# A change to a kernel

A Trainium2 kernel in raw Bass. Each change is traced through the code before it is run; then its result is given, and at the end why.

## The inputs

From the reference program:

~~~python
D_MODEL = 1024
BATCH = 1
SEQ = 256
DEPTH = 2
MIX_WIDTH = D_MODEL
HEAD_DIM = 64
ATTN_WIDTH = D_MODEL // 2
N_Q_HEADS = ATTN_WIDTH // HEAD_DIM
N_KV_HEADS = N_Q_HEADS // 4
KV_WIDTH = N_KV_HEADS * HEAD_DIM
WINDOW = 128
BLOCK = 128
ROPE_THETA = 500000.0
ROPE_DIM = HEAD_DIM // 4
CONV_WIDTH = D_MODEL // 4
CONV_K = 3
POOL_WIDTH = D_MODEL // 4
POOL_WINDOWS = (2, 4, 8, 16)
POOL_GROUP = POOL_WIDTH // len(POOL_WINDOWS)
IN_WIDTH = ATTN_WIDTH + 2 * KV_WIDTH + 3 * CONV_WIDTH + POOL_WIDTH
IN_SPLITS = (ATTN_WIDTH,
             ATTN_WIDTH + KV_WIDTH,
             ATTN_WIDTH + 2 * KV_WIDTH,
             ATTN_WIDTH + 2 * KV_WIDTH + CONV_WIDTH,
             ATTN_WIDTH + 2 * KV_WIDTH + 2 * CONV_WIDTH,
             ATTN_WIDTH + 2 * KV_WIDTH + 3 * CONV_WIDTH)
PEER_HEADS = 8
PEER_NKEYS = 128
PEER_EXPERTS = PEER_NKEYS * PEER_NKEYS
PEER_QDIM = 256
PEER_TOPK = 16
PEER_CHUNK = 128
EPS = 1e-6
MASK_VALUE = -1e30
N_A_LAYERS = DEPTH // 2
D_FF = 2816
def setup_inputs(seed=0):
    out = dict(first_inputs(seed))
    for name, value in second_inputs(seed + 1).items():
        if name != "x":
            out[name + "_2"] = value
    return out
def setup_inputs(seed=0):
    import zlib
    import numpy as np
    out = dict(_drawn_inputs(seed))
    spreads = {}
    factors = {'norm1_g': 2.974,
     'norm2_g': 22.135,
     'q_norm_g': 8.0,
     'k_norm_g': 8.0,
     'attn_sink': 8.0,
     'rg_b_a_2': 64.0,
     'rg_b_x_2': 53.217,
     'pool_scale': 3.328,
     'ffn1_pre_g_2': 7.647,
     'ffn1_post_g_2': 8.0,
     'mix_pre_g_2': 4.591,
     'mix_post_g_2': 5.218,
     'ffn2_pre_g_2': 7.686,
     'ffn2_post_g_2': 8.0,
     'rg_conv_b_2': 2.679,
     'kv_norm_g_2': 6.375}
    for name, (base, spread) in spreads.items():
        noise = np.random.default_rng([zlib.crc32(name.encode()), seed]).standard_normal(out[name].shape)
        drawn = base * np.exp(spread * noise) if base else spread * noise
        out[name] = __import__('jax').numpy.asarray(drawn.astype(out[name].dtype))
    for name, factor in factors.items():
        out[name] = (out[name] * factor).astype(out[name].dtype)
    return out
~~~

## The kernel

This version passes the check below. Parts that the changes do not touch are left out, as marked.

~~~python
from contextlib import ExitStack
import numpy as np
import concourse.bass as bass
from concourse import mybir
ALU = mybir.AluOpType
ACT = mybir.ActivationFunctionType
F32 = mybir.dt.float32
F32R = mybir.dt.float32r
I32 = mybir.dt.int32
U32 = mybir.dt.uint32
AX_X = mybir.AxisListType.X
P = 128
SEQ = 256
D = 1024
KC = D // P
TILES = SEQ // P
DEPTH = 2
EPS = 1e-6
MASKED = -1e30
LEAST = -3.0e38
HEAD = 64
Q_HEADS = 8
KV_HEADS = 2
GROUP = Q_HEADS // KV_HEADS
ROPE = HEAD // 4
ROPE_THETA = 500000.0
WINDOWS = (2, 4, 8, 16)
PAD = WINDOWS[-1]
PADDED = SEQ + 2 * PAD
ATTN_W = Q_HEADS * HEAD
KV_W = KV_HEADS * HEAD
EXPERT_HEADS = 8
KEYS = 128
EXPERTS = KEYS * KEYS
TOPK = 16
UNITS = TILES * EXPERT_HEADS
U_SLOTS = 8
V_SLOTS = 16
GRP = 8
D_FF = 2816
FF_CHUNKS = D_FF // P
D_RNN = 1344
RC = 112
R_CHUNKS = D_RNN // RC
LRU = 84
SUPER = 4
CONV_K = 4
HEADS2 = 16
SLOTS = 4
SLOT = 4096
N = 512
def program(nc, A, out):
    with ExitStack() as ctx:
        def sb(name, shape, dt=F32):
            return ctx.enter_context(nc.sbuf_tensor(name, shape, dt))
        def sem(name):
            return ctx.enter_context(nc.semaphore(name))
        ps = ctx.enter_context(nc.psum_tensor("ps", [P, 8, N], F32))
        WORK = 4
# ... lines 60 to 63 left out
        gain_pre = sb("gain_pre", [P, D])
        gain_post = sb("gain_post", [P, D])
# ... lines 66 to 70 left out
        eps = sb("eps", [P, 1])
# ... lines 72 to 95 left out
        root_table = sb("root_table", [P, 1])
        rstd = sb("rstd", [P, TILES])
# ... lines 98 to 133 left out
        ARENA = 21824
        AT_HT = SLOTS * SLOT
        AT_ARENA = AT_HT + KC * SEQ
        def overlay(name, at, shape, dt=F32):
            with ExitStack() as scope:
                if at:
                    scope.enter_context(nc.sbuf_tensor("below_" + name, [P, at], F32))
                return scope.enter_context(nc.sbuf_tensor(name, shape, dt))
# ... lines 142 to 147 left out
            def __init__(self, start=0):
                self.at = start
            def __call__(self, size, pattern=None, **kw):
                part = arena[:, self.at:self.at + size]
                self.at += size
                assert self.at <= ARENA, self.at
                return part.rearrange(pattern, **kw) if pattern else part
# ... lines 155 to 158 left out
        QK = Q_HEADS + KV_HEADS
# ... lines 160 to 173 left out
        ROPE_N = 4 * TILES * QK * ROPE // 2
# ... lines 175 to 184 left out
        AT_QUERY_LO = c2.at
# ... lines 186 to 189 left out
        ADA_N = 384
        ADA_TURNS = 6 * D // (SLOTS * ADA_N)
        BLK = 256
        ROWS = KC * BLK // D
        ada_hi = [overlay(f"ada_hi{u}", AT_ARENA + ARENA - (SLOTS - (u + 1) % SLOTS) * KC * ADA_N, [P, KC * ADA_N], F32R) for u in range(SLOTS)]
        IN_HI = ARENA - SLOTS * KC * BLK
        in_hi = [overlay(f"in_hi{u}", AT_ARENA + IN_HI + u * KC * BLK, [P, KC * BLK], F32R) for u in range(SLOTS)]
        U_AT = c2.at - U_SLOTS * D
# ... lines 198 to 200 left out
        STAYS = 2 * TILES * D + 2 * SEQ
        FF_SLOT = 2 * KC * P + D
        AT_FF = STAYS + KC * SEQ
        AT_W = AT_FF + 6 * SEQ
# ... lines 205 to 221 left out
        RNN_IN = KC * 2 * RC
# ... lines 223 to 252 left out
        slot_free = [sem(f"slot_free{i}") for i in range(SLOTS)]
        pre_in, pre_free = sem("pre_in"), sem("pre_free")
        post_in, post_free = sem("post_in"), sem("post_free")
        pe_params, dve_params, params_free = sem("pe_params"), sem("dve_params"), sem("params_free")
        bias_in = sem("bias_in")
# ... lines 258 to 265 left out
        qk_ready = sem("qk_ready")
        head_sq_ready, head_rms_ready = sem("head_sq_ready"), sem("head_rms_ready")
        zc_ready = sem("zc_ready")
        qk_done = sem("qk_done")
        qk_turned = sem("qk_turned")
        qkT_ready = sem("qkT_ready")
        scores_done = sem("scores_done")
        scores_ready = sem("scores_ready")
        probs_ready = sem("probs_ready")
        sums_ready = sem("sums_ready")
        p_turned, pT_ready = sem("p_turned"), sem("pT_ready")
        pv_done, attn_done = sem("pv_done"), sem("attn_done")
        pooled_ready, pool_done = sem("pooled_ready"), sem("pool_done")
        attn_turned, mixT_ready = sem("attn_turned"), sem("mixT_ready")
        rows_done = sem("rows_done")
        rms2_ready = sem("rms2_ready")
        key_s_ready = sem("key_s_ready")
        expert_ready = sem("expert_ready")
        top_ready, gate_ready = sem("top_ready"), sem("gate_ready")
        u_in = [sem(f"u_in{i}") for i in range(U_SLOTS)]
        u_free = sem("u_free")
        v_in = [sem(f"v_in{i}") for i in range(V_SLOTS)]
        v_free = sem("v_free")
        queries_ready, experts_open = sem("queries_ready"), sem("experts_open")
        dots_ready, acts_ready = sem("dots_ready"), sem("acts_ready")
        diag_ready, diag_free = sem("diag_ready"), sem("diag_free")
        y_ready, acc_read = sem("y_ready"), sem("acc_read")
        ff0_over, ff2_over = sem("ff0_over"), sem("ff2_over")
        hT_split = sem("hT_split")
        w_hi_ready, w_split = sem("w_hi_ready"), sem("w_split")
        gu_done, silu_ready, ff_ready = sem("gu_done"), sem("silu_ready"), sem("ff_ready")
# ... lines 297 to 308 left out
        out_stored = sem("out_stored")
        act_steps, dve_steps, pool_steps = sem("act_steps"), sem("dve_steps"), sem("pool_steps")
        def fan(eng, s):
            eng.drain().then_inc(s, 1)
        class Count:
            def __init__(self):
                self.value = 0
            def next(self):
                self.value += 1
                return self.value
            def reset(self):
                value, self.value = self.value, 0
                assert value
                return value
        FF_NAMES = [("ffn1", 0), ("ffn2", 0), ("ffn1", 1), ("ffn2", 1)]
# ... lines 324 to 329 left out
        PEEL = FF_CHUNKS % SLOTS
        TURNS = FF_CHUNKS // SLOTS
        IN_CUT = [0, BLK, ATTN_W, ATTN_W + KV_W] + [ATTN_W + 2 * KV_W + BLK * u for u in range(5)]
        def query_job(head, c):
            return c if head == 0 else 3 * head - 1 + c
        def key_job(head):
            return 3 * head + 4 if head < EXPERT_HEADS - 1 else 3 * EXPERT_HEADS - 1
        def attention_units(second):
            return [(t, list(range(GROUP * g, GROUP * g + GROUP)))
                    for t in range(TILES) for g in range((HEADS2 if second else Q_HEADS) // GROUP)]
        block = ctx.enter_context(nc.Block())
        @block.sync
        def _(sp):
            sp.dma_start(c_rows[:], A["c"].rearrange("o (k p) -> (o k) p", p=P)).then_inc(c_loaded, 16)
            sp.dma_start(pos_i[:], A["positions"].rearrange("o (t p) -> (o t) p", p=P)).then_inc(pos_loaded, 16)
            def load(n, parts, given=slot_in):
                sp.wait_ge(slot_free[n % SLOTS], 1)
                sp.sem_inc(slot_free[n % SLOTS], -1)
                for off, rows, k, m, src in parts:
                    sp.dma_start(ring[0:rows, n % SLOTS, off:off + k * m].rearrange("p (k m) -> p k m", k=k), src).then_inc(given[n % SLOTS], 16)
            with sp.Fori(0, DEPTH) as l:
                def of(name):
                    return A[name][bass.ds(l, 1)].rearrange("o a b -> (o a) b")
                sp.wait_ge(params_free, 1)
                sp.sem_inc(params_free, -1)
                sp.dma_start(mix_rows[0:6, :], A["conv_w"][bass.ds(l, 1)].rearrange("o k (c p) -> (o k c) p", p=P)).then_inc(pe_params, 16)
                sp.dma_start(mix_rows[6:8, :], A["pool_scale"][bass.ds(l, 1)].rearrange("o (c p) -> (o c) p", p=P)).then_inc(pe_params, 16)
                sp.dma_start(keys_raw[:], A["peer_keys"][bass.ds(l, 1)].rearrange("o s k d -> k (o s) d")).then_inc(pe_params, 16)
                groups = A["pool_w"][bass.ds(l, 1)].rearrange("o (c s) i e -> s i (o c) e", s=2)
                for s in range(2):
                    sp.dma_start(pool_w[HEAD * s:HEAD * s + HEAD, :, HEAD * s:HEAD * s + HEAD], groups[s]).then_inc(pe_params, 16)
                for part in range(2):
                    sp.dma_start(ada_bias[4 * part:4 * part + 4],
                                 A["b_ada"][bass.ds(l, 1)].rearrange("o (h i u n) -> h (o u) i n", h=2, u=4, n=ADA_N)[part]).then_inc(bias_in, 16)
                w_ada = of("w_ada").rearrange("(k p) n -> p k n", p=P)
                for part in range(2):
                    with sp.Fori(0, ADA_TURNS // 2) as i:
                        for u in range(4):
                            load(u, [(0, P, KC, ADA_N, w_ada[:, :, bass.ds(i * (4 * ADA_N) + (part * 3 * D + u * ADA_N), ADA_N)])])
                    name, gain, given, free = (("norm1_g", gain_pre, pre_in, pre_free), ("norm2_g", gain_post, post_in, post_free))[part]
                    sp.wait_ge(free, 1)
                    sp.sem_inc(free, -1)
                    sp.dma_start(gain[:], A[name][bass.ds(l, 1)].to_broadcast([P, D])).then_inc(given, 16)
                sp.dma_start(qk_gain[:, 0:Q_HEADS, :], A["q_norm_g"][bass.ds(l, 1)].unsqueeze(1).to_broadcast([P, Q_HEADS, HEAD])).then_inc(dve_params, 16)
                sp.dma_start(qk_gain[:, Q_HEADS:QK, :], A["k_norm_g"][bass.ds(l, 1)].unsqueeze(1).to_broadcast([P, KV_HEADS, HEAD])).then_inc(dve_params, 16)
                sp.dma_start(sink[:], A["attn_sink"][bass.ds(l, 1)].to_broadcast([P, Q_HEADS])).then_inc(dve_params, 16)
                w_in = of("w_in").rearrange("(k p) n -> p k n", p=P)
                for u in range(8):
                    load(u, [(0, P, KC, IN_CUT[u + 1] - IN_CUT[u], w_in[:, :, IN_CUT[u]:IN_CUT[u + 1]])])
                w_out = of("w_out").rearrange("(k p) n -> p k n", p=P)
                for u in range(4):
                    load(u, [(0, P, 2, D, w_out[:, 2 * u:2 * u + 2, :])], plain_in)
                w_q = of("peer_wq").rearrange("(k p) n -> p k n", p=P)
                for u in range(8):
                    load(u, [(0, P, KC, BLK, w_q[:, :, u * BLK:(u + 1) * BLK])])
            def gain(name, layer, pre):
                src = A[name][layer:layer + 1, :] if layer is not None else A[name].unsqueeze(0)
                sp.wait_ge(pre_free if pre else post_free, 1)
                sp.sem_inc(pre_free if pre else post_free, -1)
                sp.dma_start((gain_pre if pre else gain_post)[:], src.to_broadcast([P, D])).then_inc(pre_in if pre else post_in, 16)
            def feed_forward(f):
                name, layer = FF_NAMES[f]
                w_g = A[name + "_w_gate_2"][layer].rearrange("(k p) n -> p k n", p=P)
                w_u = A[name + "_w_up_2"][layer].rearrange("(k p) n -> p k n", p=P)
                w_d = A[name + "_w_down_2"][layer].rearrange("(j p) n -> p j n", p=P)
                gain(name + "_pre_g_2", layer, True)
                def chunk(n, j):
                    load(n, [(0, P, KC, P, w_g[:, :, bass.ds(j * P, P)]),
                             (KC * P, P, KC, P, w_u[:, :, bass.ds(j * P, P)]),
                             (2 * KC * P, P, 1, D, w_d[:, bass.ds(j, 1), :])])
                n0 = first[f"ff{f}"]
                for j in range(PEEL):
                    chunk(n0 + j, j)
                with sp.Fori(0, TURNS) as i:
                    for u in range(SLOTS):
                        chunk(n0 + PEEL + u, i * SLOTS + (PEEL + u))
                gain(name + "_post_g_2", layer, False)
            feed_forward(0)
            rows = [("rg_conv_w_2", 0, CONV_K), ("rg_conv_b_2", 4, 1), ("rg_b_a_2", 5, 1), ("rg_b_x_2", 6, 1), ("rg_lambda_2", 7, 1)]
            for name, row, count in rows:
                src = A[name][0] if count > 1 else A[name]
                sp.dma_start(rnn_rows[row * R_CHUNKS:(row + count) * R_CHUNKS, :], src.rearrange("k (c p) -> (k c) p", p=RC)).then_inc(rnn_rows_in, 16)
            gain("mix_pre_g_2", 0, True)
            w = A["rg_w_in_2"][0].rearrange("(k p) n -> p k n", p=P)
            for u in range(R_CHUNKS):
                at = (u + R_CHUNKS // 2) % R_CHUNKS * 2 * RC
                load(first["rnn_in"] + u, [(0, P, KC, 2 * RC, w[:, :, at:at + 2 * RC])])
            gain("mix_post_g_2", 0, False)
            w = A["rg_w_out_2"][0].rearrange("(c p) n -> p c n", p=RC)
            for u in range(R_CHUNKS):
                load(first["rnn_out"] + u, [(0, RC, 1, D, w[:, u:u + 1, :])])
            feed_forward(1)
            sp.dma_start(wf[:], A["w_fgate_2"].rearrange("(k p) n -> p k n", p=P)).then_inc(wf_in, 16)
# ... lines 423 to 442 left out
        def _(pool):
# ... lines 444 to 455 left out
            for i in range(ROPE // 2):
                g.memset(inv_freq[:, i:i + 1], float(ROPE_THETA ** (-2.0 * i / ROPE))).then_inc(const_steps, 1)
                pool.wait_ge(const_steps, build.next())
            g.memset(eps[:], EPS).then_inc(const_steps, 1)
            pool.wait_ge(const_steps, build.next())
            g.memset(pool_w[:], 0.0).then_inc(const_steps, 1)
# ... lines 462 to 494 left out
            with pool.Fori(0, DEPTH) as l:
# ... lines 496 to 532 left out
                def u_row(p, k):
                    pool.wait_ge(u_free, 1)
                    pool.sem_inc(u_free, -1)
                    g.indirect_dma_start(u_ring[:, k % U_SLOTS, :], None, A["peer_u"],
                                         bass.IndirectOffsetOnAxis(expert[:, p, k:k + 1], 0)).then_inc(u_in[k % U_SLOTS], 16)
                def v_row(p, k):
                    pool.wait_ge(v_free, 1)
                    pool.sem_inc(v_free, -1)
                    g.indirect_dma_start(v_ring[:, k, :], None, A["peer_v"],
                                         bass.IndirectOffsetOnAxis(expert[:, p, k:k + 1], 0)).then_inc(v_in[k], 16)
                def unit_rows(p, first_half):
                    for half in range(first_half, TOPK // GRP):
                        for j in range(GRP):
                            u_row(p, half * GRP + j)
                        for j in range(GRP):
                            v_row(p, half * GRP + j)
# ... lines 549 to 594 left out
        def _(act):
# ... lines 596 to 601 left out
            a.activation(c_act[:], ps[:, 0, 0:KC], ACT.Silu).then_inc(c_act_ready, 1)
            def mean_square(source, t, give):
                a.activation(junk, source, ACT.Square, accum_out=mean_sq[:, t:t + 1]).then_inc(act_steps, 1)
                act.wait_ge(act_steps, steps.next())
                a.activation(rms[:, t:t + 1], mean_sq[:, t:t + 1], ACT.Sqrt, bias=eps[:], scale=1.0 / D).then_inc(give, 1)
            def norm_x():
                for t in range(TILES):
                    act.wait_ge(x_ready, 1)
                    act.sem_inc(x_ready, -1)
                    mean_square(x[:, t, :], t, rms_ready)
                act.sem_inc(act_steps, -steps.reset())
            def acc_rows(t):
                return ps[:, 2 * t:2 * t + 2, :].rearrange("p b n -> p (b n)")
            def norm_acc(last):
                a.activation(root_table[:], eps[:], ACT.Sqrt).then_inc(act_steps, 1)
                act.wait_ge(act_steps, steps.next())
                for t in range(TILES):
                    act.wait_ge(rows_done, 1)
                    act.sem_inc(rows_done, -1)
                    if t == TILES - 1:
                        act.sem_inc(slot_free[last % SLOTS], 1)
                    mean_square(acc_rows(t), t, rms2_ready)
                act.sem_inc(act_steps, -steps.reset())
            def evacuate_hT_tile(t, target, banks):
                for half in range(2):
                    act.wait_ge(hT_turned, 1)
                    act.sem_inc(hT_turned, -1)
                    a.activation(target[:, 4 * half:4 * half + 4, t * P:(t + 1) * P],
                                 ps[:, banks + 2 * t + half, :].rearrange("p (k t) -> p k t", t=P), ACT.Copy).then_inc(hT_ready, 1)
            def evacuate_hT(target):
                for t in range(TILES):
                    evacuate_hT_tile(t, target, WORK)
            def high(n, hi, width, dmas=1):
                slot = n % SLOTS
                act.wait_ge(slot_in[slot], dmas * 16)
                act.sem_inc(slot_in[slot], -dmas * 16)
                a.activation(hi[slot][:, 0:width], ring[:, slot, 0:width], ACT.Copy).then_inc(w_hi_ready, 1)
            def bank(j):
                return WORK + j % 4
# ... lines 641 to 665 left out
            with act.Fori(0, DEPTH) as l:
                for u in range(3):
                    high(u, ada_hi, KC * ADA_N)
                act.wait_ge(x_ready, TILES)
                act.wait_ge(params_turned, 1)
# ... lines 671 to 673 left out
                def mod_block(i, u):
                    act.wait_ge(job_done, 1)
                    act.sem_inc(job_done, -1)
                    act.sem_inc(slot_free[u], 1)
                    a.activation(mod.rearrange("p s d -> p (s d)")[:, bass.ds(i * (4 * ADA_N) + u * ADA_N, ADA_N)], ps[:, bank(u), 0:ADA_N],
                                 ACT.Copy).then_inc(job_taken, 1)
# ... lines 680 to 685 left out
                for n in range(2 * SLOTS):
# ... lines 687 to 696 left out
                    if n in (4, 5):
                        evacuate_hT_tile(n - 4, hT_hi, 0)
                act.sem_inc(act_steps, -steps.reset())
                fan(act, mod_ready)
                job = 0
                for b in range(8):
# ... lines 703 to 722 left out
                    if b == 3:
                        act.wait_ge(head_sq_ready, 1)
                        act.sem_inc(head_sq_ready, -1)
                        a.activation(head_rms[:], head_sq[:], ACT.Sqrt, bias=eps[:], scale=1.0 / HEAD).then_inc(head_rms_ready, 1)
                fan(act, zc_ready)
                for t in range(TILES):
# ... lines 729 to 734 left out
                act.wait_ge(qk_turned, 1)
                act.sem_inc(qk_turned, -1)
                a.activation(kT, ps[:, WORK + 2, 0:SEQ], ACT.Copy).then_inc(qkT_ready, 1)
                softmax_exps(TILES * KV_HEADS, scores, True)
                act.wait_ge(pool_done, 1)
                act.sem_inc(pool_done, -1)
                for cc in range(2):
                    a.activation(mixT[:, 6 + cc, :], ps[:, WORK + 2, cc * SEQ:(cc + 1) * SEQ], ACT.Copy, scale=mix_cols[:, 6 + cc:7 + cc])
                for t in range(TILES):
                    act.wait_ge(attn_turned, 1)
                    act.sem_inc(attn_turned, -1)
                    a.activation(mixT[:, 0:4, t * P:(t + 1) * P], ps[:, WORK + t, :].rearrange("p (c t) -> p c t", t=P),
                                 ACT.Copy).then_inc(mixT_ready, 1)
                high(0, in_hi, KC * BLK)
                high(1, in_hi, KC * BLK)
                norm_x()
                evacuate_hT(hT_hi)
                def key_products(head):
                    act.wait_ge(job_done, 1)
                    act.sem_inc(job_done, -1)
                    a.activation(key_s.rearrange("p (t n) h k -> p t n (h k)", t=TILES)[:, :, head, :],
                                 ps[:, bank(key_job(head)), :].rearrange("p (t k) -> p t k", t=TILES),
                                 ACT.Copy).then_inc(job_taken, 1)
                    fan(act, key_s_ready)
                for head in range(EXPERT_HEADS):
                    for c in range(2):
                        act.wait_ge(job_done, 1)
                        act.sem_inc(job_done, -1)
                        if c == 1 and head < EXPERT_HEADS - SLOTS:
                            act.sem_inc(slot_free[head % SLOTS], 1)
                        if c == 1 and head >= EXPERT_HEADS - SLOTS:
# ... lines 766 to 775 left out
                def gate_exp(p):
                    act.wait_ge(top_ready, 1)
                    act.sem_inc(top_ready, -1)
                    a.activation(gate_e[:, p, :], top[:, p, :], ACT.Exp, bias=neg_top[:, p, :], accum_out=gate_sum[:, p, :]).then_inc(gate_ready, 1)
                def gelu(half):
                    act.wait_ge(dots_ready, 1)
                    act.sem_inc(dots_ready, -1)
                    a.activation(acts[:, half, :], dots[:, half, :], ACT.Gelu).then_inc(acts_ready, 1)
                gate_exp(0)
                with act.Fori(0, UNITS // 2 - 1) as n2:
                    for p in range(2):
                        gelu(0)
# ... lines 788 to 794 left out
            def high_ff(n):
                high(n, w_hi_slots, FF_SLOT, 3)
            def high_block(n):
                high(n, w_hi_slots, KC * BLK)
            def high_rnn(n):
                slot = n % SLOTS
                act.wait_ge(slot_in[slot], 16)
                act.sem_inc(slot_in[slot], -16)
                rows, width = (P, RNN_IN) if n < first["rnn_out"] else (RC, D)
                a.activation(rnn_hi[0:rows, slot, 0:width], ring[0:rows, slot, 0:width], ACT.Copy).then_inc(w_hi_ready, 1)
            def feed_forward(f, ahead):
                n0 = first[f"ff{f}"]
                def silu(b):
                    act.wait_ge(gu_done, 1)
                    act.sem_inc(gu_done, -1)
                    a.activation(silu_g[:, b, :], ps[:, WORK + b, 0:SEQ], ACT.Silu).then_inc(silu_ready, 1)
# ... lines 811 to 835 left out
            def evacuate(j, dst, function, gate_half=False):
                nonlocal job
                act.wait_ge(job_done, 1)
                act.sem_inc(job_done, -1)
                block = first["rnn_in"] + j // 2 + (R_CHUNKS // 2 if gate_half else 0)
                if j % 2 == 1:
                    act.sem_inc(slot_free[block % SLOTS], 1)
                a.activation(dst, ps[0:RC, bank(job), 0:SEQ], function).then_inc(job_taken, 1)
                job += 1
                if j % 2 == 1:
                    high_rnn(block + 2)
            def inputs(s):
                for j in range(3 * s, 3 * s + 3):
                    evacuate(j, rec_in[:, j, CONV_K - 1:], ACT.Copy)
                fan(act, rec_in_ready)
            def gates(s):
# ... lines 852 to 858 left out
                fan(act, act_steps)
                act.wait_ge(act_steps, steps.next())
                for j in range(3 * s, 3 * s + 3):
                    ins = a.activation(decay_a[:, j, :], gate_r[:, j, :], ACT.Exp, scale=decay_neg[:, j:j + 1])
                ins.then_inc(act_steps, 1)
                act.wait_ge(act_steps, steps.next())
                for j in range(3 * s, 3 * s + 3):
                    ins = a.activation(gate_r[:, j, :], gate_r[:, j, :], ACT.Tanh, scale=decay_pos[:, j:j + 1])
                ins.then_inc(gates_ready, 1)
            def roots(s):
                act.wait_ge(root_in, 1)
                act.sem_inc(root_in, -1)
                part = gate_r[:, 3 * s:3 * s + 3, :]
                a.activation(part, part, ACT.Sqrt).then_inc(root_ready, 1)
            inputs(0)
            inputs(1)
# ... lines 875 to 891 left out
            fan(act, act_steps)
            act.wait_ge(act_steps, steps.next())
            for lo, hi in ((0, 3), (3, 6), (6, 8)):
                ins = a.activation(gate_g[:, lo:hi, :], gate_g[:, lo:hi, :], ACT.Gelu_apprx_tanh)
# ... lines 896 to 965 left out
        def _(pe):
# ... lines 967 to 978 left out
            def bank(j):
                return WORK + j % 4
            def turn_h_tile(t, banks):
                pe.wait_ge(h_ready, 1)
                pe.sem_inc(h_ready, -1)
                for half in range(2):
                    for k in range(4):
                        ins = nc.tensor.transpose(ps[:, banks + 2 * t + half, k * P:(k + 1) * P],
                                                  h[:, t, (4 * half + k) * P:(4 * half + k + 1) * P], ident[:])
                    ins.then_inc(hT_turned, 1)
            def turn_h():
                for t in range(TILES):
                    turn_h_tile(t, WORK)
            def weights(n):
                pe.wait_ge(plain_in[n % SLOTS], 16)
                pe.sem_inc(plain_in[n % SLOTS], -16)
                return ring[:, n % SLOTS, :]
            def three_passes(where, pairs):
                for k, (w_high, w_low, s_high, s_low) in enumerate(pairs):
                    mm(where, w_high, s_high, start=(k == 0), stop=False)
                    mm(where, w_high, s_low, start=False, stop=False)
                    ins = mm(where, w_low, s_high, start=False, stop=(k == len(pairs) - 1))
                return ins
            def split_weights(n, hi, width):
                pe.wait_ge(w_split, 1)
                pe.sem_inc(w_split, -1)
                return [part[:, 0:KC * width].rearrange("p (k n) -> p k n", k=KC) for part in (hi[n % SLOTS], ring_lo[:, n % SLOTS, :])]
            def channel_job(j, w, col, low):
                pe.wait_ge(job_taken, 1)
                pe.sem_inc(job_taken, -1)
                cols = slice(col, col + P)
                three_passes(ps[:, bank(j), 0:SEQ], [(w[0][:, k, cols], w[1][:, k, cols], hT_hi[:, k, :], low[:, k, :])
                                                     for k in range(KC)]).then_inc(job_done, 1)
            def token_job(j, w, width, t, low):
                pe.wait_ge(job_taken, 1)
                pe.sem_inc(job_taken, -1)
                tokens = slice(t * P, (t + 1) * P)
                three_passes(ps[:, bank(j), 0:width], [(hT_hi[:, k, tokens], low[:, k, tokens], w[0][:, k, :], w[1][:, k, :])
                                                       for k in range(KC)]).then_inc(job_done, 1)
            def accumulate_rows(parts, start, stop, n_slot=None):
                for t in range(TILES):
                    for i, (source, w) in enumerate(parts):
                        for c in range(2):
                            ins = mm(ps[:, 2 * t + c, :], source[:, t * P:(t + 1) * P], w[:, c * N:(c + 1) * N],
                                     start=start and i == 0, stop=stop and i == len(parts) - 1)
                    if stop:
                        ins.then_inc(rows_done, 1)
                return ins
            def row_product(n, count, sources, rows):
                per = len(sources) // count
                for u in range(count):
                    w = weights(n + u)[0:rows].rearrange("p (k n) -> p k n", n=D)
                    for k in range(per):
                        i = u * per + k
                        ins = accumulate_rows([(sources[i], w[:, k, :])], i == 0, i == len(sources) - 1)
                    if u < count - 1:
                        ins.then_inc(slot_free[(n + u) % SLOTS], 1)
            def attend(second):
                units = attention_units(second)
                keys_of, turned = (lambda i: kT2[:, i // 2, :], pT2) if second else (lambda i: kT, pT)
                S = scores2 if second else scores
                def score(u):
                    t, heads = units[u]
                    n = P * (t + 1) if second else SEQ
                    for i, head in enumerate(heads):
                        where = ps[:, WORK + 2 * (u % 2) + i // 2, (i % 2) * SEQ:(i % 2) * SEQ + n]
                        query = qTz2[:, head // GROUP, head % GROUP, :] if second else qTz[:, head, :]
                        ins = mm(where, query[:, t * P:(t + 1) * P], keys_of(head)[:, 0:n], start=True, stop=not second)
                        if second:
                            ins = mm(where, ident[:, head:head + 1].to_broadcast([P, P]), neg_cT[:, 0:n], start=False, stop=True)
                    ins.then_inc(scores_done, 1)
# ... lines 1050 to 1077 left out
            with pe.Fori(0, DEPTH) as l:
# ... lines 1079 to 1087 left out
                pe.sem_inc(bias_in, -2 * 16)
                def mod_block(part, i, u):
                    w = split_weights(u, ada_hi, ADA_N)
                    pe.wait_ge(job_taken, 1)
# ... lines 1092 to 1151 left out
                def key_products(head):
                    pe.wait_ge(queries_ready, 1)
                    pe.sem_inc(queries_ready, -1)
                    pe.wait_ge(job_taken, 1)
                    pe.sem_inc(job_taken, -1)
                    for t in range(TILES):
                        for c in range(2):
                            ins = mm(ps[:, bank(key_job(head)), (2 * t + c) * KEYS:(2 * t + c + 1) * KEYS],
                                     qpT[:, head % 2, c, t * P:(t + 1) * P], keysT[:, c, :], start=True, stop=True)
                    ins.then_inc(job_done, 1)
# ... lines 1162 to 1190 left out
                def gate_up(n, b):
                    pe.wait_ge(w_split, 1)
                    pe.sem_inc(w_split, -1)
                    hi = w_hi[:, n % SLOTS, :].rearrange("p (k m) -> p k m", m=P)
                    lo = ring_lo[:, n % SLOTS, 0:FF_SLOT].rearrange("p (k m) -> p k m", m=P)
                    for g in range(2):
                        ins = three_passes(ps[:, WORK + b, g * SEQ:(g + 1) * SEQ],
                                           [(hi[:, g * KC + k, :], lo[:, g * KC + k, :], hT_hi[:, k, :], hT_lo[:, k, :]) for k in range(KC)])
                    ins.then_inc(gu_done, 1)
                def down(n, b, start=False, stop=False):
                    pe.wait_ge(ff_ready, 1)
                    pe.sem_inc(ff_ready, -1)
                    hi, lo = w_hi[:, n % SLOTS, 2 * KC * P:], ring_lo[:, n % SLOTS, 2 * KC * P:FF_SLOT]
                    ins = accumulate_rows([(ff_hi[:, b, :], hi), (ff_hi[:, b, :], lo), (ff_lo[:, b, :], hi)], start, stop)
                    if not stop:
                        ins.then_inc(slot_free[n % SLOTS], 1)
# ... lines 1207 to 1334 left out
        def _(dve):
# ... lines 1336 to 1372 left out
            for part in (part1, part2, part3):
                v.scalar_tensor_tensor(angle[:, 0], angle[:, 1], -part, angle[:, 0], ALU.mult, ALU.add).then_inc(dve_steps, 1)
                dve.wait_ge(dve_steps, steps.next())
            v.tensor_scalar(angle[:, 2], angle[:, 0], pi, -pi, ALU.min, ALU.max).then_inc(dve_steps, 1)
# ... lines 1377 to 1385 left out
            def scaled(t, scale):
                dve.wait_ge(rms_ready, 1)
                dve.sem_inc(rms_ready, -1)
                v.reciprocal(rstd[:, t:t + 1], rms[:, t:t + 1]).then_inc(dve_steps, 1)
                dve.wait_ge(dve_steps, steps.next())
                return v.scalar_tensor_tensor(h[:, t, :], x[:, t, :], rstd[:, t:t + 1], scale, ALU.mult, ALU.mult)
            def normalise(scale, shift):
                for t in range(TILES):
                    ins = scaled(t, scale)
                    if shift is not None:
                        ins.then_inc(dve_steps, 1)
                        dve.wait_ge(dve_steps, steps.next())
                        ins = v.tensor_tensor(h[:, t, :], h[:, t, :], shift, ALU.add)
                    ins.then_inc(h_ready, 1)
            def low(n, hi, width):
                slot = n % SLOTS
                dve.wait_ge(w_hi_ready, 1)
                dve.sem_inc(w_hi_ready, -1)
                v.tensor_tensor(ring_lo[:, slot, 0:width], ring[:, slot, 0:width], hi[slot][:, 0:width].bitcast(F32),
                                ALU.subtract).then_inc(w_split, 1)
            def split_hT_tile(t, low_part, banks):
                for k in range(2):
                    dve.wait_ge(hT_ready, 1)
                    dve.sem_inc(hT_ready, -1)
                    part = (slice(None), slice(4 * k, 4 * k + 4), slice(t * P, (t + 1) * P))
                    v.tensor_tensor(low_part[part], ps[:, banks + 2 * t + k, :].rearrange("p (k t) -> p k t", t=P),
                                    hT_hi[part].bitcast(F32), ALU.subtract).then_inc(hT_split, 1)
            def split_hT(low_part):
                for t in range(TILES):
                    split_hT_tile(t, low_part, WORK)
            def acc_rows(t):
                return ps[:, 2 * t:2 * t + 2, :].rearrange("p b n -> p (b n)")
            def add_gated(t, segment):
                v.tensor_tensor(h[:, t, :], acc_rows(t), mod[:, segment, :], ALU.mult).then_inc(dve_steps, 1)
                dve.wait_ge(dve_steps, steps.next())
                v.tensor_tensor(x[:, t, :], x[:, t, :], h[:, t, :], ALU.add).then_inc(x_ready, 1)
            def add_normed(weight, give):
                dve.wait_ge(post_in, 16)
                dve.sem_inc(post_in, -16)
                for t in range(TILES):
                    dve.wait_ge(rms2_ready, 1)
                    dve.sem_inc(rms2_ready, -1)
                    v.reciprocal(rstd[:, t:t + 1], rms[:, t:t + 1]).then_inc(dve_steps, 1)
                    dve.wait_ge(dve_steps, steps.next())
                    v.scalar_tensor_tensor(h[:, t, :], acc_rows(t), rstd[:, t:t + 1], gain_post[:], ALU.mult, ALU.mult).then_inc(dve_steps, 1)
                    dve.wait_ge(dve_steps, steps.next())
                    v.scalar_tensor_tensor(x[:, t, :], h[:, t, :], weight, x[:, t, :], ALU.mult, ALU.add).then_inc(give, 1)
                dve.sem_inc(post_free, 1)
                dve.sem_inc(dve_steps, -steps.reset())
            def pre_norm():
                dve.wait_ge(pre_in, 16)
                dve.sem_inc(pre_in, -16)
                normalise(gain_pre[:], None)
                fan(dve, pre_free)
                dve.sem_inc(dve_steps, -steps.reset())
            def softmax_rows(second):
                units = attention_units(second)
                S = scores2 if second else scores
                def rows(u):
                    t, heads = units[u]
                    b = u % 2
                    n = P * (t + 1) if second else SEQ
# ... lines 1448 to 1454 left out
                    else:
                        for pair in range(2):
                            ins = v.tensor_tensor(S[:, b, 2 * pair:2 * pair + 2, :],
                                                  ps[:, WORK + 2 * b + pair, :].rearrange("p (i t) -> p i t", t=SEQ),
                                                  window[:, t:t + 1, :].to_broadcast([P, 2, SEQ]), ALU.add)
                    ins.then_inc(dve_steps, 1)
                    dve.wait_ge(dve_steps, steps.next())
# ... lines 1462 to 1470 left out
                def close(u):
# ... lines 1472 to 1483 left out
                    v.tensor_tensor(dst.rearrange("p (i d) -> p i d", d=HEAD),
                                    ps[:, 2 + b, 0:GROUP * HEAD].rearrange("p (i d) -> p i d", d=HEAD),
                                    row_inv[:, b, :].unsqueeze(2).to_broadcast([P, GROUP, HEAD]), ALU.mult).then_inc(attn_done, 1)
                for u in range(len(units)):
                    rows(u)
# ... lines 1489 to 1492 left out
            with dve.Fori(0, DEPTH) as l:
# ... lines 1494 to 1501 left out
                dve.sem_inc(mod_ready, -1)
                dve.wait_ge(pre_in, 16)
                dve.sem_inc(pre_in, -16)
                v.scalar_tensor_tensor(mod[:, 1, :], mod[:, 1, :], 1.0, gain_pre[:], ALU.add, ALU.mult).then_inc(dve_steps, 1)
                dve.wait_ge(dve_steps, steps.next())
                dve.sem_inc(pre_free, 1)
# ... lines 1508 to 1521 left out
                dve.sem_inc(mod_ready, -1)
                dve.wait_ge(post_in, 16)
                dve.sem_inc(post_in, -16)
                v.scalar_tensor_tensor(mod[:, 4, :], mod[:, 4, :], 1.0, gain_post[:], ALU.add, ALU.mult).then_inc(dve_steps, 1)
                dve.wait_ge(dve_steps, steps.next())
                dve.sem_inc(post_free, 1)
                def low_in(b):
                    low(b, in_hi, KC * (IN_CUT[b + 1] - IN_CUT[b]))
# ... lines 1530 to 1544 left out
                dve.wait_ge(dve_steps, steps.next())
                v.tensor_tensor(qk[:], qk[:], head_rms[:].unsqueeze(3).to_broadcast([P, TILES, QK, HEAD]), ALU.mult).then_inc(dve_steps, 1)
                dve.wait_ge(dve_steps, steps.next())
                low_in(6)
# ... lines 1549 to 1556 left out
                for n, (part, turn) in enumerate(((first_half, cos), (second_half, sin), (second_half, cos), (first_half, sin))):
                    v.tensor_tensor(rope_t[:, n], part, turn, ALU.mult).then_inc(dve_steps, 1)
                    dve.wait_ge(dve_steps, steps.next())
                v.tensor_tensor(first_half, rope_t[:, 0], rope_t[:, 1], ALU.subtract).then_inc(dve_steps, 1)
# ... lines 1561 to 1572 left out
                def best_keys(s):
                    v.max(best[:, s, 0:8], half_s[:, s, :]).then_inc(dve_steps, 1)
                    dve.wait_ge(dve_steps, steps.next())
                    v.max_index(best_i[:, s, 0:8], best[:, s, 0:8], half_s[:, s, :]).then_inc(dve_steps, 1)
                    dve.wait_ge(dve_steps, steps.next())
                    v.match_replace(half_r[:, s, :], best[:, s, 0:8], half_s[:, s, :], LEAST).then_inc(dve_steps, 1)
                    dve.wait_ge(dve_steps, steps.next())
                    v.max(best[:, s, 8:16], half_r[:, s, :]).then_inc(dve_steps, 1)
                    dve.wait_ge(dve_steps, steps.next())
                    v.max_index(best_i[:, s, 8:16], best[:, s, 8:16], half_r[:, s, :]).then_inc(dve_steps, 1)
                    dve.wait_ge(dve_steps, steps.next())
                def best_pairs(p):
                    v.tensor_tensor(cand[:].rearrange("p (i j) -> p i j", i=TOPK), best[:, 0, :].unsqueeze(2).to_broadcast([P, TOPK, TOPK]),
                                    best[:, 1, :].unsqueeze(1).to_broadcast([P, TOPK, TOPK]), ALU.add).then_inc(dve_steps, 1)
                    dve.wait_ge(dve_steps, steps.next())
                    v.max(top[:, p, 0:8], cand[:]).then_inc(dve_steps, 1)
# ... lines 1589 to 1606 left out
                    for s in range(2):
                        v.tensor_tensor(onehot[:], place_f[:, s, :].unsqueeze(2).to_broadcast([P, TOPK, TOPK]),
                                        iota16[:].unsqueeze(1).to_broadcast([P, TOPK, TOPK]), ALU.is_equal).then_inc(dve_steps, 1)
                        dve.wait_ge(dve_steps, steps.next())
                        v.tensor_tensor(onehot[:], onehot[:], best_f[:, s, :].unsqueeze(1).to_broadcast([P, TOPK, TOPK]), ALU.mult).then_inc(dve_steps, 1)
                        dve.wait_ge(dve_steps, steps.next())
                        v.tensor_reduce(chosen[:, s, :], onehot[:], AX_X, ALU.add).then_inc(dve_steps, 1)
# ... lines 1614 to 1617 left out
                def route(n, p):
                    v.tensor_copy(half_s[:].rearrange("p h k -> p (h k)"), key_s[:, bass.ds(n, 1), :, :].rearrange("p n h k -> p (n h k)")).then_inc(dve_steps, 1)
                    dve.wait_ge(dve_steps, steps.next())
                    for s in range(2):
                        best_keys(s)
                    best_pairs(p)
# ... lines 1624 to 1693 left out
            def low_ff(n):
                low(n, w_hi_slots, FF_SLOT)
            def low_block(n):
                low(n, w_hi_slots, KC * BLK)
            def feed_forward(f, ahead, give=x_ready):
                n0 = first[f"ff{f}"]
                def gated(b):
                    dve.wait_ge(silu_ready, 1)
                    dve.sem_inc(silu_ready, -1)
                    v.tensor_tensor(silu_g[:, b, :], silu_g[:, b, :], ps[:, WORK + b, SEQ:2 * SEQ], ALU.mult).then_inc(dve_steps, 1)
                    dve.wait_ge(dve_steps, steps.next())
                    v.tensor_copy(ff_hi[:, b, :], silu_g[:, b, :]).then_inc(dve_steps, 1)
                    dve.wait_ge(dve_steps, steps.next())
                    v.tensor_tensor(ff_lo[:, b, :], silu_g[:, b, :], ff_hi[:, b, :].bitcast(F32), ALU.subtract).then_inc(ff_ready, 1)
# ... lines 1708 to 1742 left out
            def low_rnn(n):
                slot = n % SLOTS
                rows, width = (P, RNN_IN) if n < first["rnn_out"] else (RC, D)
                dve.wait_ge(w_hi_ready, 1)
                dve.sem_inc(w_hi_ready, -1)
                v.tensor_tensor(ring_lo[0:rows, slot, 0:width], ring[0:rows, slot, 0:width], rnn_hi[0:rows, slot, 0:width].bitcast(F32),
                                ALU.subtract).then_inc(w_split, 1)
# ... lines 1750 to 1777 left out
            def convolve(s):
                dve.wait_ge(rec_in_ready, 1)
                dve.sem_inc(rec_in_ready, -1)
                chunks = range(3 * s, 3 * s + 3)
                for j in chunks:
                    ins = v.tensor_scalar(rec[:, j, :], rec_in[:, j, CONV_K - 1:], rnn_cols[:, 3, j:j + 1], rnn_cols[:, 4, j:j + 1], ALU.mult, ALU.add)
                for k in range(CONV_K - 1):
                    ins.then_inc(dve_steps, 1)
                    dve.wait_ge(dve_steps, steps.next())
                    for j in chunks:
                        ins = v.scalar_tensor_tensor(rec[:, j, :], rec_in[:, j, k:k + SEQ], rnn_cols[:, k, j:j + 1], rec[:, j, :], ALU.mult, ALU.add)
                ins.then_inc(rec_ready, 1)
            def squares(s):
                c = slice(3 * s, 3 * s + 3)
                dve.wait_ge(gates_ready, 1)
                dve.sem_inc(gates_ready, -1)
                v.tensor_tensor(gate_i[:, c], gate_i[:, c], rec[:, c], ALU.mult).then_inc(dve_steps, 1)
                dve.wait_ge(dve_steps, steps.next())
                v.tensor_tensor(rec[:, c], decay_a[:, c], decay_a[:, c], ALU.mult).then_inc(dve_steps, 1)
                dve.wait_ge(dve_steps, steps.next())
                v.scalar_tensor_tensor(gate_r[:, c], rec[:, c], 1.0, gate_r[:, c], ALU.add, ALU.mult).then_inc(root_in, 1)
            def recur(s):
                c = slice(3 * s, 3 * s + 3)
                dve.wait_ge(root_ready, 1)
                dve.sem_inc(root_ready, -1)
                v.tensor_tensor(gate_i[:, c], gate_i[:, c], gate_r[:, c], ALU.mult).then_inc(dve_steps, 1)
                dve.wait_ge(dve_steps, steps.next())
                for j in range(3 * s, 3 * s + 3):
                    ins = v.tensor_tensor_scan(rec[:, j, :], decay_a[:, j, :], gate_i[:, j, :], 0.0, ALU.mult, ALU.add)
                ins.then_inc(dve_steps, 1)
                dve.wait_ge(dve_steps, steps.next())
            def gated_rows(s):
                c = slice(3 * s, 3 * s + 3)
                dve.wait_ge(gelu_ready, 1)
                dve.sem_inc(gelu_ready, -1)
                v.tensor_tensor(gate_g[:, c], gate_g[:, c], rec[:, c], ALU.mult).then_inc(dve_steps, 1)
                dve.wait_ge(dve_steps, steps.next())
                v.tensor_copy(out_hi[0:RC, c], gate_g[:, c]).then_inc(dve_steps, 1)
                dve.wait_ge(dve_steps, steps.next())
                v.tensor_tensor(out_lo[0:RC, c], gate_g[:, c], out_hi[0:RC, c].bitcast(F32), ALU.subtract).then_inc(rnn_out_ready, 1)
# ... lines 1818 to 1884 left out
INPUTS = [
# ... lines 1886 to 1892 left out
def kernel(**inputs):
# ... lines 1894 to 1897 left out
    for name in INPUTS:
# ... lines 1899 to 1902 left out
        views[name] = nc.dram_tensor("in_" + name, a.shape, mybir.dt.from_np(a.dtype), kind="ExternalInput").ap()
    out = nc.dram_tensor("out", (1, SEQ, D), F32, kind="ExternalOutput").ap()
# ... lines 1905 to 1907 left out
~~~

## The check

Each version is built for the chip and then run in the instruction-level simulator with its race detector on. The run must end, and the outputs must be finite and agree with the reference within bounds. A version can fail by a data race, a semaphore race, a deadlock, NaN or inf, wrong values, a read of memory that it has not written, or a refusal by the build. The simulator fills memory that was never written with NaN and refuses most reads of bytes that still belong to an earlier tile.

## Change 1, to the kernel above

~~~diff
--- before.py
+++ after.py
@@ -278,7 +278,7 @@
         pooled_ready, pool_done = sem("pooled_ready"), sem("pool_done")
         attn_turned, mixT_ready = sem("attn_turned"), sem("mixT_ready")
         rows_done = sem("rows_done")
-        rms2_ready = sem("rms2_ready")
+        rows_open, rms2_ready = sem("rows_open"), sem("rms2_ready")
         key_s_ready = sem("key_s_ready")
         expert_ready = sem("expert_ready")
         top_ready, gate_ready = sem("top_ready"), sem("gate_ready")
@@ -350,6 +350,14 @@
             with sp.Fori(0, DEPTH) as l:
                 def of(name):
                     return A[name][bass.ds(l, 1)].rearrange("o a b -> (o a) b")
+                w_ada = of("w_ada").rearrange("(k p) n -> p k n", p=P)
+                def load_ada(part, i, u):
+                    load(u, [(0, P, KC, ADA_N, w_ada[:, :, bass.ds(i * (4 * ADA_N) + (part * 3 * D + u * ADA_N), ADA_N)])])
+                def load_gain(name, gain, given, free):
+                    sp.wait_ge(free, 1)
+                    sp.sem_inc(free, -1)
+                    sp.dma_start(gain[:], A[name][bass.ds(l, 1)].to_broadcast([P, D])).then_inc(given, 16)
+                load_ada(0, 0, 0)
                 sp.wait_ge(params_free, 1)
                 sp.sem_inc(params_free, -1)
                 sp.dma_start(mix_rows[0:6, :], A["conv_w"][bass.ds(l, 1)].rearrange("o k (c p) -> (o k c) p", p=P)).then_inc(pe_params, 16)
@@ -361,15 +369,13 @@
                 for part in range(2):
                     sp.dma_start(ada_bias[4 * part:4 * part + 4],
                                  A["b_ada"][bass.ds(l, 1)].rearrange("o (h i u n) -> h (o u) i n", h=2, u=4, n=ADA_N)[part]).then_inc(bias_in, 16)
-                w_ada = of("w_ada").rearrange("(k p) n -> p k n", p=P)
-                for part in range(2):
-                    with sp.Fori(0, ADA_TURNS // 2) as i:
-                        for u in range(4):
-                            load(u, [(0, P, KC, ADA_N, w_ada[:, :, bass.ds(i * (4 * ADA_N) + (part * 3 * D + u * ADA_N), ADA_N)])])
-                    name, gain, given, free = (("norm1_g", gain_pre, pre_in, pre_free), ("norm2_g", gain_post, post_in, post_free))[part]
-                    sp.wait_ge(free, 1)
-                    sp.sem_inc(free, -1)
-                    sp.dma_start(gain[:], A[name][bass.ds(l, 1)].to_broadcast([P, D])).then_inc(given, 16)
+                for n in range(1, 2 * SLOTS):
+                    load_ada(0, n // SLOTS, n % SLOTS)
+                load_gain("norm1_g", gain_pre, pre_in, pre_free)
+                with sp.Fori(0, ADA_TURNS // 2) as i:
+                    for u in range(4):
+                        load_ada(1, i, u)
+                load_gain("norm2_g", gain_post, post_in, post_free)
                 sp.dma_start(qk_gain[:, 0:Q_HEADS, :], A["q_norm_g"][bass.ds(l, 1)].unsqueeze(1).to_broadcast([P, Q_HEADS, HEAD])).then_inc(dve_params, 16)
                 sp.dma_start(qk_gain[:, Q_HEADS:QK, :], A["k_norm_g"][bass.ds(l, 1)].unsqueeze(1).to_broadcast([P, KV_HEADS, HEAD])).then_inc(dve_params, 16)
                 sp.dma_start(sink[:], A["attn_sink"][bass.ds(l, 1)].to_broadcast([P, Q_HEADS])).then_inc(dve_params, 16)
@@ -618,6 +624,7 @@
                 for t in range(TILES):
                     act.wait_ge(rows_done, 1)
                     act.sem_inc(rows_done, -1)
+                    act.sem_inc(rows_open, 1)
                     if t == TILES - 1:
                         act.sem_inc(slot_free[last % SLOTS], 1)
                     mean_square(acc_rows(t), t, rms2_ready)
@@ -747,6 +754,8 @@
                                  ACT.Copy).then_inc(mixT_ready, 1)
                 high(0, in_hi, KC * BLK)
                 high(1, in_hi, KC * BLK)
+                a.activation(root_table[:], eps[:], ACT.Sqrt).then_inc(act_steps, 1)
+                act.wait_ge(act_steps, steps.next())
                 norm_x()
                 evacuate_hT(hT_hi)
                 def key_products(head):
@@ -1423,13 +1432,15 @@
                 dve.wait_ge(post_in, 16)
                 dve.sem_inc(post_in, -16)
                 for t in range(TILES):
+                    dve.wait_ge(rows_open, 1)
+                    dve.sem_inc(rows_open, -1)
+                    v.scalar_tensor_tensor(h[:, t, :], acc_rows(t), weight, gain_post[:], ALU.mult, ALU.mult).then_inc(dve_steps, 1)
                     dve.wait_ge(rms2_ready, 1)
                     dve.sem_inc(rms2_ready, -1)
                     v.reciprocal(rstd[:, t:t + 1], rms[:, t:t + 1]).then_inc(dve_steps, 1)
-                    dve.wait_ge(dve_steps, steps.next())
-                    v.scalar_tensor_tensor(h[:, t, :], acc_rows(t), rstd[:, t:t + 1], gain_post[:], ALU.mult, ALU.mult).then_inc(dve_steps, 1)
-                    dve.wait_ge(dve_steps, steps.next())
-                    v.scalar_tensor_tensor(x[:, t, :], h[:, t, :], weight, x[:, t, :], ALU.mult, ALU.add).then_inc(give, 1)
+                    steps.next()
+                    dve.wait_ge(dve_steps, steps.next())
+                    v.scalar_tensor_tensor(x[:, t, :], h[:, t, :], rstd[:, t:t + 1], x[:, t, :], ALU.mult, ALU.add).then_inc(give, 1)
                 dve.sem_inc(post_free, 1)
                 dve.sem_inc(dve_steps, -steps.reset())
             def pre_norm():
~~~

### Trace

1. Hunks in order.
   - Semaphore `rows_open` is added.
   - SP: `load_ada(0, 0, 0)` moves ahead of the `params_free` wait. The part 0 w_ada loads become unrolled calls, part 1 stays a loop, and the gain loads go through `load_gain`. Touched: ring slots 0-3, `slot_free`, `slot_in`, `pre_*`, `post_*`.
   - ACT `norm_acc`: `rows_open` goes up by 1 per tile, before `mean_square`.
   - ACT layer body: an extra Sqrt of `eps` into `root_table` before `norm_x`, counted on `act_steps`.
   - DVE `add_normed`: waits for `rows_open`, computes h = acc * weight * gain_post from PSUM, then waits for `rms2_ready`, takes the reciprocal, and computes x = h * rstd + x. PSUM banks are 0,1 for t=0 and 2,3 for t=1.

2. Do the SP loads keep their number and sources? ADA_TURNS = 6144 // 1536 = 4, so the old part 0 ran 2 turns of 4, eight loads. The new code issues n=0 first and then `range(1, 8)`.
   - n=1: i=0, u=1, column 384.
   - n=4: i=1, u=0, column 1536.
   - n=7: i=1, u=3, column 1536+1152=2688, ending at 3072 = 3*D.
   - Part 1 starts at 3072, and its last load is at 3072+1536+1152=5760, ending at 6144.

   Slots run 0,1,2,3,0,1,2,3 as before. The start given to `bass.ds` is now a plain integer for part 0. `chunk(n0 + j, j)` gives it an integer in the same way, and an integer start is an ordinary slice. Columns and slots agree.

3. Can the earlier slot 0 load hang or overwrite something? `load` still runs `sp.wait_ge(slot_free[n % SLOTS], 1)` and then takes the token. In layer 1 that token comes from layer 0's users of slot 0. Layer 0's parameters, w_in, w_out and peer_wq loads were all issued before SP reaches it, so nothing layer 0 needs sits behind this wait. In layer 0, `c_rows` and `pos_i` are still issued ahead of the loop. The place that gives the initial tokens, and the lines that give slot 0 at a layer's end, are left out. The protection of slot 0 has to come from its own `slot_free` token, since `params_free` is taken only once per layer and says nothing of the ring in the printed lines. No fault shows in the printed lines.

4. Does any consumer need parameters before slot 0? ACT begins with `high(0)`, `high(1)`, `high(2)` on `slot_in` and only then waits for `params_turned`. SP issues slot 0, then the parameters and biases, then slots 1 and 2. All parameter DMAs are issued before SP can block on a reused slot at n=4. PE's `bias_in` total is still 2*16. `load_gain` keeps norm1 between the parts and norm2 after them, with the same wait, decrement and +16.

5. The extra Sqrt: `root_table` is [P, 1] and `eps` is SBUF, written by the pool's memset during setup. Its input is the same tile that `bias=eps[:]` reads. It adds one to `act_steps` and calls `steps.next()` once. `norm_x` then adds its own steps and subtracts the whole count in `act.sem_inc(act_steps, -steps.reset())`. If the count is 0 beforehand, the values are 1, 2, 3, then minus 3. The write of `root_table` is waited for, so the later write in `norm_acc` is ordered behind it. Balanced.

6. Tokens of `rows_open`: `norm_acc` gives one per tile, two per call, and `add_normed` takes two per call. With t=0 and t=1 both given early the value is 2, and DVE takes it to 1 and then 0. Only ACT increments and only DVE waits. The calling lines are left out, but `rms2_ready` has the same counts in the same two functions, so the pairing is the old one. The matmuls reach DVE through PE's `rows_done`, ACT's wait on it, and ACT's increment after that wait. The accumulated data is therefore complete when DVE starts. No semaphore race follows.

7. `dve_steps`: per tile the first product adds 1 and the reciprocal adds 1. `steps.next()` is called twice and the wait is for the second value: 2 for t=0, 4 for t=1 if the count is 0 beforehand. The reset subtracts the whole count, then 4. Both `h` and `rstd` are complete before the last instruction, which answers the Trainium skill's warning that the DRAIN does not protect a same-engine read of a fresh [P, 1] scalar. Algebra: (acc * weight * gain) * rstd + x equals the old weight * (acc * rstd * gain) + x up to rounding. Operands: one PSUM input and one SBUF input in the first product, which is legal.

8. Is the earlier write of `h[:, t, :]` free of old readers? PE's transposes of h precede, on PE's queue, the matmuls that raise `rows_done`, and DVE starts behind that signal. `junk`, which ACT writes at this time, is defined in left-out lines, so whether it shares bytes with h cannot be told here.

9. What orders ACT's and DVE's reads of the accumulator banks? ACT issues:
   `act.sem_inc(rows_open, 1)`
   `mean_square(acc_rows(t), t, rms2_ready)`
   The Square reads `ps[:, 0:2, :]` for t=0, 1024 fp32 per partition, over all four quadrants. DVE issues:
   `dve.wait_ge(rows_open, 1)`
   `v.scalar_tensor_tensor(h[:, t, :], acc_rows(t), weight, gain_post[:], ...)`
   This reads the same banks 0 and 1. The wait on `rms2_ready`, which formerly came before the PSUM read, now follows it. `rows_open` is raised before the Square is even issued, so it orders the two reads neither way.

10. Do they overlap in time? For t=0, ACT at 0.833 ns per element needs about 850 ns plus its fixed part for 1024 elements. DVE at one element per cycle needs about 1067 ns plus its own. Both start just after the same signal, so both stream banks 0 and 1 together. If DVE has fallen behind, t=0 could escape, but normally it stands idle at this wait. For t=1 the same pair meets on banks 2 and 3, unless tile 0's DVE work delays it past ACT's Square. DVE's tile 0 waits for ACT's tile 0 statistic and then does two more instructions, so tile 1 may overlap only partly.

11. Is read against read harmless? The Trainium skill's page "PSUM — Partial Sum Buffer" says that two engines on one bank and quadrant at once collide, ScalarE read with VectorE read included. It says the chip does not arbitrate, and the readers mostly get wrong data. Before the change, DVE's read of tile 0 could meet only ACT's read of tile 1, on other banks. The new pair shares the banks exactly. By the stated rule it is an unordered bank conflict.

12. Weighing: the load reshuffle, the table preload, the counts and the algebra all hold in the printed lines. The only fault found is the simultaneous ACT and DVE read of banks 0-1, and likely 2-3, in the first `norm_acc`/`add_normed` pair after the layers. No byte is written by either read, so a detector that flags only pairs with a write would let it through with right values. That is the main doubt. The forecast is a PSUM bank conflict reported as a data race, first met at tile 0.

Verdict before the run: it fails with a data race (chance of passing: 42 in 100).

### Result

The version failed with a data race.

~~~text
PsumBankConflict: PSUM bank conflict (core 0): DVE READ(ps) and the earlier Activation READ(ps) both use PSUM bank 0, partitions 0-31, and nothing orders them: the earlier instruction is Activation instruction #445 and engine DVE is only synchronized with Activation instructions through #444.
Prior Instruction I-2292 : ACT Activation out=[dt.float32@h_ext_set+2048:[[3072, 128], [1, 1024]], dt.float32@mean_sq_set:[[2, 128], [1, 1]]] in=[dt.float32@ps_set:[[4096, 128], [1, 1024]], 0, 1, 0] func=ActivationFunctionType.Square  update:S[act_steps]++1
Current Instruction I-10366 : DVE TensorScalarPtr out=[dt.float32@h_ext_set:[[3072, 128], [1, 1024]]] in=[dt.float32@ps_set:[[4096, 128], [1, 1024]], 0.5, dt.float32@gain_post_set:[[1024, 128], [1, 1024]]] op0=AluOpType.mult reverse0=False op1=AluOpType.mult reverse1=False apply_transpose=False is_tensor_scalar_addr=False is_scalar_tensor_tensor=True is_tensor_tensor_scan=False negate_second_output=False  update:S[dve_steps]++1
~~~

## Trying a fix

Steps 9 to 11 found it: DVE TensorScalarPtr I-10366 is the product with weight 0.5, Activation I-2292 (#445) the Square. Both read bank 0; DVE is synchronized through #444 only. `rows_open` must follow the Square's completion, which still leaves the Sqrt beside the product.

~~~diff
--- before.py
+++ after.py
@@ -607,7 +607,9 @@
             act.sem_inc(c_turned, -1)
             a.activation(c_act[:], ps[:, 0, 0:KC], ACT.Silu).then_inc(c_act_ready, 1)
-            def mean_square(source, t, give):
+            def mean_square(source, t, give, opened=None):
                 a.activation(junk, source, ACT.Square, accum_out=mean_sq[:, t:t + 1]).then_inc(act_steps, 1)
                 act.wait_ge(act_steps, steps.next())
+                if opened is not None:
+                    act.sem_inc(opened, 1)
                 a.activation(rms[:, t:t + 1], mean_sq[:, t:t + 1], ACT.Sqrt, bias=eps[:], scale=1.0 / D).then_inc(give, 1)
             def norm_x():
@@ -625,8 +627,7 @@
                     act.wait_ge(rows_done, 1)
                     act.sem_inc(rows_done, -1)
-                    act.sem_inc(rows_open, 1)
                     if t == TILES - 1:
                         act.sem_inc(slot_free[last % SLOTS], 1)
-                    mean_square(acc_rows(t), t, rms2_ready)
+                    mean_square(acc_rows(t), t, rms2_ready, rows_open)
                 act.sem_inc(act_steps, -steps.reset())
             def evacuate_hT_tile(t, target, banks):
~~~

The increment now follows ACT's wait for the Square, so DVE's read of each tile's two banks is ordered after it; ACT's next Square uses the other two. `rows_open` still rises twice and falls twice per call, and the counts on `act_steps` and `dve_steps` stay. In the message `junk` starts at 2048 of a row of 3072, clear of `h`. The remaining risk is a fault hidden in later code; a pass is likely. Chance of passing: 88 in 100.

The patched version passed the check.

The run confirms that raising `rows_open` after the wait for the Square removes the conflict; the patched version was not run on a chip. The patch cures the fault. It gives up the overlap of DVE's product with ACT's Square of the same tile and leaves its place beside the Sqrt. The load reshuffle and the extra Sqrt stay, passing together with the rest; no run tested either alone.

## Why change 1 failed

The deciding rule is in the Trainium skill's page "PSUM — Partial Sum Buffer": two engines may not use one bank and quadrant at once, reads included.

Before the change `dve.wait_ge(rms2_ready, 1)` stood before the DVE read. That signal comes from the Sqrt, which ACT issues after waiting on `act_steps` for the Square.

A chip would likely be harmed too, by the PSUM page: ScalarE read with VectorE read raised `PSUM_COLLISION`, the run ended with status 1004, and colliding readers mostly got wrong data. Here ACT issues its Square just after it raises the `rows_open` that DVE waits for, and both engines read the same 1024 elements per partition. This kernel on a chip: not run.

The trace in hindsight. Steps 9 to 11 decided it, and they hold.

Recounted: `ADA_TURNS` is 4, with the last load ending at 6144; if the count is 0 beforehand, `dve_steps` waits for 2 and 4 and resets 4; 1024 elements take about 853 ns on ACT and 1067 ns on DVE.

The result settles step 12's main doubt: the checker does flag a pair of reads. The message names bank 0 only; by the code, tile 1's banks 2 and 3 are a likely second pair, and the moved increment orders both tiles. Step 4 said too much of "all parameter DMAs": the three `dve_params` loads and both gain loads come after the load n=4, as they did before the change. Only the `pe_params` and `bias_in` loads come ahead of it. Steps 3, 6 and 8 rested partly on left-out lines. The load reshuffle, the extra Sqrt and the early product stay in the patched version, which supports what steps 2 to 7 conclude; the bytes of `junk` are now visible as `h_ext_set+2048`.

To carry over. When a change moves a PSUM read ahead of a wait to overlap it with another engine, check which instruction that wait had proved complete: two reads of one bank and quadrant by ScalarE and VectorE also need an order.
